# A change to a kernel

A Trainium2 kernel in Tile. Each change is traced through the code before it is run; then its result is given, and at the end why.

## The inputs

From the reference program:

~~~python
D_MODEL = 1024
BATCH = 1
SEQ = 256
DEPTH = 2
HEAD_DIM = 64
EPS = 1e-6
S5_WIDTH = 256
S5_GROUP = 16
S5_GROUPS = S5_WIDTH // S5_GROUP
S5_STATE = 64
CONV_WIDTH = D_MODEL - S5_WIDTH
CONV_HEADS = CONV_WIDTH // HEAD_DIM
CONV_K = 3
IN_EVEN = S5_WIDTH + 3 * CONV_WIDTH
MOBA_HEADS = 4
NSA_HEADS = 12
NSA_KV_HEADS = 2
NSA_GROUP = NSA_HEADS // NSA_KV_HEADS
MOBA_W = MOBA_HEADS * HEAD_DIM
NSA_W = NSA_HEADS * HEAD_DIM
KV_W = NSA_KV_HEADS * HEAD_DIM
IN_ODD = 3 * MOBA_W + NSA_W + 6 * KV_W + 3 * NSA_HEADS
MOBA_BLOCK = 256
MOBA_TOPK = 3
CMP_BLOCK = 32
CMP_STRIDE = 16
CMP_HIDDEN = 256
SEL_BLOCK = 64
SEL_TOPK = 8
WINDOW = 512
Q_BLOCK = 64
FORCED_SCORE = 1e4
N_GROUPS = 4
EXPERTS_PER_GROUP = 4
N_EXPERTS = N_GROUPS * EXPERTS_PER_GROUP
EXPERT_TOPK = 2
EXPERT_FF = 256
kernel_name = 'hybrid_s5_conv_moba_nsa_hmoe'
~~~

The reference program's inputs, by name, type and shape:

~~~text
x: float32 [1, 256, 1024]
ev_norm_mix: float32 [1, 1024]
ev_w_in: float32 [1, 1024, 2560]
ev_w_out: float32 [1, 1024, 1024]
s5_lam_re: float32 [1, 16, 64]
s5_lam_im: float32 [1, 16, 64]
s5_log_dt: float32 [1, 16]
s5_b_re: float32 [1, 16, 64, 16]
s5_b_im: float32 [1, 16, 64, 16]
s5_c_re: float32 [1, 16, 16, 64]
s5_c_im: float32 [1, 16, 16, 64]
s5_d: float32 [1, 256]
s5_w_glu: float32 [1, 256, 256]
conv_w: float32 [1, 3, 768]
conv_b: float32 [1, 768]
od_norm_mix: float32 [1, 1024]
od_w_in: float32 [1, 1024, 2340]
od_w_out: float32 [1, 1024, 1024]
moba_q_norm: float32 [1, 64]
moba_k_norm: float32 [1, 64]
nsa_q_norm: float32 [1, 64]
nsa_kcmp_norm: float32 [1, 64]
nsa_ksel_norm: float32 [1, 64]
nsa_kwin_norm: float32 [1, 64]
cmp_pe_k: float32 [1, 32, 64]
cmp_w1_k: float32 [1, 2048, 256]
cmp_w2_k: float32 [1, 256, 64]
cmp_pe_v: float32 [1, 32, 64]
cmp_w1_v: float32 [1, 2048, 256]
cmp_w2_v: float32 [1, 256, 64]
moe_norm: float32 [2, 1024]
moe_w_group: float32 [2, 1024, 4]
moe_b_group: float32 [2, 4]
moe_w_expert: float32 [2, 1024, 16]
moe_b_expert: float32 [2, 16]
moe_w_gate: float32 [2, 16, 1024, 256]
moe_w_up: float32 [2, 16, 1024, 256]
moe_w_down: float32 [2, 16, 256, 1024]
~~~

## The kernel

This version passes the check below. Parts that the changes do not touch are left out, as marked.

~~~python
import math
from contextlib import ExitStack
import concourse.bass as bass
import concourse.tile as tile
from concourse import mybir
from concourse._compat import with_exitstack
F32 = mybir.dt.float32
F32R = mybir.dt.float32r
BF = mybir.dt.bfloat16
I32 = mybir.dt.int32
AF = mybir.ActivationFunctionType
OP = mybir.AluOpType
AX = mybir.AxisListType
EPS = 1e-6
RND = 12582912.0
LOG2E = 1.4426950408889634
LN2H, LN2L = 0.693359375, -2.12194440e-4
EXPC = (1 / 720, 1 / 120, 1 / 24, 1 / 6, 0.5, 1.0, 1.0)
NEG = -1e30
P = 128
_CST = {}
_SML = {}
_S5 = {}
def _table(d, items):
    o = 0
    for n, w in items:
        d[n] = (o, w)
        o += w
    return o
NCST = _table(_CST, [("tri", 128), ("iota", 64), ("cmask", 128), ("m01", 32), ("blk", 128), ("rep", 192), ("bm", 6),
                     ("least", 16), ("sel", 20)])
NSM0 = 8 * 3 + 12 + 32 + 128
NSML = _table(_SML, [("ldt", 8), ("lr", 8), ("li", 8), ("trig", 12), ("gcol", 32), ("ident", 128),
                     ("d", 2), ("cw", 18), ("cb", 6), ("gain", 6),
                     ("rb", 40), ("wr", 320), ("pe", 32), ("w2", 256)])
NS5 = _table(_S5, [("b", 256), ("c", 256), ("glu", 512)])
EV_SPLIT = 'vvvvvvvvvvvvvvvvvvvv'
EV_STEPS = '0000000001111111111221111000'
EV_CONV = 'vvvvvv'
OD_SPLIT = 'vvvvvvvvvvvvvvppvvpppvvppppppppppppp'
OD_ORDER = 'T0 S3 C1 M3 E2 Q V-1 D'
EV_OUT_POOL = ()
OD_OUT_POOL = (1, 3, 5, 9, 11, 13)
OD_WAIT = {1: 3, 3: 3, 4: 2, 5: 3, 6: 1, 7: 3}
FIX = 6
OD_SLABS = [(0, 512), (512, 292), (804, 512), (1316, 512), (1828, 512)]
@with_exitstack
def tile_trunk(ctx: ExitStack, tc: tile.TileContext, x, cst, sml, s5c, ev_w_in, ev_w_out, od_w_in, od_w_out,
               cw1k, cw1v, w_gate, w_up, w_down, out):
    nc = tc.nc
    pe, ve, ac, po, sy = nc.tensor, nc.vector, nc.scalar, nc.gpsimd, nc.sync
    cpool = ctx.enter_context(tc.tile_pool(name="consts", bufs=1))
    ring = ctx.enter_context(tc.tile_pool(name="ring", bufs=10))
    big = ctx.enter_context(tc.tile_pool(name="big", bufs=1))
    psum = ctx.enter_context(tc.tile_pool(name="psum", bufs=2, space=bass.MemoryType.PSUM))
    def ps(tag, shape, dt=F32):
        return psum.tile(shape, dt, name=tag, tag=tag, bufs={"acc": 3, "mm": 2, "tp": 2, "o": 1}[tag])
    ctx.enter_context(tc.manual_schedule())
    h = big.tile([P, 2, 1024], F32, name="h")
    S = cpool.tile([P, NSML], F32, name="sml")
    C = cpool.tile([P, NCST], F32, name="cst")
    sy.dma_start(S[:, :NSM0], sml[:, :NSM0])
    def load_x(f):
        v = slice(f * 512, (f + 1) * 512)
        sy.dma_start(h[:, :, v], x[:, v].rearrange("(t p) n -> p t n", p=P))
    load_x(0)
    def cs(n):
        o, w = _CST[n]
        return C[:, o:o + w]
    def sm(n):
        o, w = _SML[n]
        return S[:, o:o + w]
    ident = sm("ident")
    zero = cpool.tile([P, P], BF, name="zero")
    ve.memset(zero, 0.0)
    spare = cpool.tile([P, 1], F32, name="spare")
    ve.memset(spare, 1.0)
    gcol = sm("gcol").rearrange("p (i c) -> p i c", i=4)
    def slab():
        return ring.tile([P, 2048], F32, name="slab")
    def load_ev(i, parts=1):
        out = []
        for k in range(2):
            s = slab().rearrange("p (i n) -> p i n", i=2)
            n = 2 // parts
            for m in range(parts):
                o = 4 * i + 2 * k + m * n
                sy.dma_start(s[:, m * n:(m + 1) * n], ev_w_in[o:o + n].rearrange("i p n -> p i n"))
                if o == 0:
                    load_x(1)
            out += [s[:, m].rearrange("p (c n) -> p c n", c=8) for m in range(2)]
        return out
    def load_od(i):
        off, n = OD_SLABS[i]
        out = []
        for k in range(2):
            s = slab()[:, :4 * n]
            sy.dma_start(s, bass.AP(tensor=od_w_in.tensor, offset=od_w_in.offset + off * 1024 + k * 4 * n,
                                    ap=[[8 * n, P], [1, 4 * n]]))
            out.append(s.rearrange("p (c n) -> p c n", c=4))
        return out
    def load_out(src):
        out = []
        for k in range(4):
            s = slab().rearrange("p (c n) -> p c n", c=2)
            sy.dma_start(s, src[k * 2 * P:(k + 1) * 2 * P, :].rearrange("(c p) n -> p c n", p=P))
            out += [s[:, 0], s[:, 1]]
        return out
    def expert(w, l, e):
        return w[l, e] if isinstance(e, int) else w[l, bass.ds(e, 1)].rearrange("o a b -> (o a) b")
    def load_expert(l, e, s=None):
        return [load_half(l, e, m, slab() if s is None else s[m]) for m in range(2)]
    def load_half(l, e, m, s):
        v = s.rearrange("p (k c n) -> p k c n", k=2, c=4)
        for k, w in enumerate((w_gate, w_up)):
            sy.dma_start(v[:, k], expert(w, l, e).rearrange("(p c) f -> p c f", c=8)[:, 4 * m:4 * m + 4])
        return v
    def load_down(l, es):
        out = []
        for e in es:
            s = slab().rearrange("p (c n) -> p c n", c=2)
            sy.dma_start(s, expert(w_down, l, e).rearrange("(p c) d -> p c d", c=2))
            out.append(s)
        return out
    MAGIC = float(0x5F3759DF)
    half = [slice(0, 64), slice(64, 128)]
    def rsq2(pool, y, v, shape, eng=None):
        e = eng or ve
        t = [pool.tile(list(shape), F32, name=f"rsq{i}_{len(shape)}_{shape[-1]}", bufs=2) for i in range(2)]
# ... lines 130 to 139 left out
    def sumsq(ss, t):
        junk = big.tile([P, 1024], BF, name="junk")
        ac.activation(junk, h[:, t], AF.Square, accum_out=ss[:, t:t + 1])
    def rstd(ss, eng=None):
        rs = big.tile([P, 2], F32, name="rs", bufs=2)
        (eng or ve).tensor_scalar(ss, ss, 1.0 / 1024, EPS, op0=OP.mult, op1=OP.add)
        rsq2(big, rs, ss, (P, 2), eng)
        return rs
    def root_rstd(ss, rs):
        e = [big.tile([P, 2], F32, name=f"rt{i}", bufs=2) for i in range(2)]
        ve.scalar_tensor_tensor(ss[:, 0], ss[:, 1], 1.0 / 1024, ss[:, 0], op0=OP.mult, op1=OP.add)
        ac.activation(e[0], ss[:, 0], AF.Sqrt)
        yield
        ve.reciprocal(rs, e[0])
        ve.tensor_tensor(e[1], rs, rs, op=OP.mult)
        ve.scalar_tensor_tensor(e[1], e[1], -0.5, ss[:, 0], op0=OP.mult, op1=OP.mult)
        ve.scalar_tensor_tensor(rs, e[1], 1.5, rs, op0=OP.add, op1=OP.mult)
    def new_ss():
        return big.tile([P, 2], F32, name="ss", bufs=2)
    def split(hi, lo, src, eng=None):
        ac.activation(hi, src, AF.Copy)
        (eng or ve).tensor_tensor(lo, src, hi.bitcast(F32), op=OP.subtract)
    def copy(i, o, s):
        if i % 2:
            ac.activation(o, s, AF.Copy)
        else:
            ve.tensor_copy(o, s)
    def col(v, c):
        return v[:, c * P:(c + 1) * P]
    def h_T(i):
        xh = big.tile([P, 8, 256], F32R, name="xh")
        xl = big.tile([P, 8, 256], F32R, name="xl")
        def steps():
            for c0 in range(0, 8, 2):
                p = ps("acc", [P, 2, 2, P])
                for c in range(2):
                    for t in range(2):
                        pe.transpose(p[:, c, t], col(h[:, t], c0 + c), ident)
                for lo in range(2):
                    for c in range(2):
                        g = gcol[:, i, c0 + c:c0 + c + 1]
                        w = p[:, c].rearrange("p t n -> p (t n)")
                        if lo:
                            ve.scalar_tensor_tensor(xl[:, c0 + c], w, g, xh[:, c0 + c].bitcast(F32), op0=OP.mult,
                                                    op1=OP.subtract)
                        else:
                            ac.activation(xh[:, c0 + c], w, AF.Copy, scale=g)
                yield c0
        return xh, xl, steps()
    def warm(n):
        p = ps("tp", [P, 512])
        for _ in range(n):
            pe.matmul(p.rearrange("p (a n) -> p a n", a=4), zero, zero[:, None, :].to_broadcast([P, 4, P]), start=True,
                      stop=True)
    def late_consts():
        nonlocal identb, trib, cmaskb, onesb, wr
        identb = cpool.tile([P, P], BF, name="identb")
        po.tensor_copy(identb, ident)
        trib = cpool.tile([P, P], BF, name="trib")
        po.tensor_copy(trib, cs("tri"))
        cmaskb = cpool.tile([P, P], BF, name="cmaskb")
        po.tensor_copy(cmaskb, cs("cmask"))
        onesb = cpool.tile([P, P], BF, name="onesb")
        po.memset(onesb, 1.0)
# ... lines 204 to 209 left out
    def even():
        with tc.tile_pool(name="even", bufs=1, reuse_waits="tile") as sp:
            order = [("u", 0), ("u", 1)] + [(k, j) for j in range(6) for k in ("xc", "gc", "gb")]
            W, slabs = {}, {}
            def weights(i):
                if i < 20:
                    wh = sp.tile([P, 8, P], F32R, name="w", bufs=6)
                    wl = sp.tile([P, 8, P], F32R, name="w", bufs=6)
                    W[i] = [wh, wl]
                    if i:
                        parts(i, 0, 8)
            def parts(i, a, b):
                wh, wl = W[i][:2]
                split(wh[:, a:b], wl[:, a:b], slabs[i // 4][i % 4][:, a:b], po if EV_SPLIT[i] == 'p' else ve)
            s5 = S5(sp)
            s5.first()
            slabs[0] = load_ev(0, 2)
            s5.load()
            s5.tail = s5.prep()
            next(s5.tail)
            slabs[1] = load_ev(1)
            sy.dma_start(S[:, NSM0:], sml[:, NSM0:])
# ... lines 232 to 238 left out
            def mm(i, c0, c1):
                if c0 == 0:
                    W[i].append(ps("mm" if i > 1 else "acc", [P, 256]))
                wh, wl, p = W[i]
                for n, (a, b) in enumerate(((wh, xh), (wh, xl), (wl, xh))):
                    for c in range(c0, c1):
                        pe.matmul(p, a[:, c], b[:, c], start=(c == 0 and n == 0), stop=(c == 7 and n == 2))
                return p
# ... lines 247 to 258 left out
            sumsq(ss, 1)
            rs = rstd(ss)
            rB = sp.tile([P, 2, 256], F32, name="rB")
            yh = big.tile([P, 8, 256], F32R, name="yh")
            yl = big.tile([P, 8, 256], F32R, name="yl")
            uT = sp.tile([P, 2, 256], F32, name="uT")
            z = sp.tile([P, 258], F32, name="z")
            ve.memset(z[:, 0:2], 0.0)
            st = {}
            tt = ve.tensor_tensor
            steps = s5.steps(yh, yl)
            at = {i: int(EV_STEPS[i]) for i in range(20)}
            dense = None
            for i, (k, j) in enumerate(order):
# ... lines 273 to 275 left out
                if k == "u":
                    st[j] = p
                    if j:
                        pr = ps("tp", [P, 256])
                        for t in range(2):
                            pe.transpose(pr[:, t * P:(t + 1) * P], rs[:, t:t + 1].to_broadcast([P, P]), ident)
                        ac.activation(rB[:, 0], pr, AF.Copy)
                        ac.activation(rB[:, 1], pr, AF.Square)
                        for t in range(2):
                            tt(uT[:, t], st[t], rB[:, 0], op=OP.mult)
                        s5.shuffle(uT)
                        slabs[4] = load_ev(4)
                        wo = load_out(ev_w_out)
                elif k == "xc":
                    st["xc"] = sp.tile([P, 256], F32, name="xc")
                    tt(st["xc"], p, rB[:, 1], op=OP.mult)
                elif k == "gc":
                    tt(z[:, 2:], p, st["xc"], op=OP.mult)
                    cv = sp.tile([P, 256], F32, name="cv")
                    cw, cb = sm("cw").rearrange("p (k j) -> p k j", k=3), sm("cb")
                    ac.activation(cv, z[:, 0:256], AF.Identity, scale=cw[:, 0, j:j + 1], bias=cb[:, j:j + 1])
                    ve.scalar_tensor_tensor(cv, z[:, 1:257], cw[:, 1, j:j + 1], cv, op0=OP.mult, op1=OP.add)
                    ve.scalar_tensor_tensor(cv, z[:, 2:258], cw[:, 2, j:j + 1], cv, op0=OP.mult, op1=OP.add)
                    (po if EV_CONV[j] == 'p' else ve).tensor_tensor(cv, cv, rB[:, 0], op=OP.mult)
                    st["cv"] = cv
                else:
                    y = sp.tile([P, 256], F32, name="yb", tag="xc")
                    tt(y, p, st["cv"], op=OP.mult)
                    split(yh[:, 2 + j], yl[:, 2 + j], y)
                if i == 17:
                    dense = Dense(lambda: sp.tile([P, 1024], F32R, name="w", bufs=6), 1024,
                                  [((2 + i) % 8, wo[i], 0) for i in range(8)], yh, yl, EV_OUT_POOL)
                if i > 17:
                    dense.weights(2)
                for _ in range(at.get(i, 0)):
                    next(steps)
            go = lambda n: [next(steps) for _ in range(n)]
            bank = {(t, f): ps("o" if t * f else "acc", [P, 512]) for t in range(2) for f in range(2)}
            hooks = {i: (lambda i=i: go(int(EV_STEPS[20 + i]))) for i in range(8)}
            dense.run(0, 8, bank, 2, hooks, 2, 2, router_in)
    class Dense:
        def __init__(s, alloc, n, units, yh, yl, pool):
            s.alloc, s.n, s.units, s.yh, s.yl, s.pool, s.W, s.done = alloc, n, units, yh, yl, pool, {}, 0
        def weights(s, k):
            while s.done < min(k, len(s.units)):
                _, v, o = s.units[s.done]
                wh, wl = s.alloc(), s.alloc()
                ac.activation(wh, v[:, o:o + s.n], AF.Copy)
                (po if s.done in s.pool else ve).tensor_tensor(wl, v[:, o:o + s.n], wh.bitcast(F32), op=OP.subtract)
                s.W[s.done] = wh, wl
                s.done += 1
        def mm(s, i, t, acc, first, last, fs=None):
            c = s.units[i][0]
            wh, wl = s.W[i]
            for m, (a, b) in enumerate(((s.yh, wh), (s.yl, wh), (s.yh, wl))):
                for f in fs or range(s.n // 512):
                    pe.matmul(acc[t, f], a[:, c, t * P:(t + 1) * P], b[:, f * 512:(f + 1) * 512],
                              start=(first and m == 0), stop=(last and m == 2))
        def run(s, i0, i1, acc, ahead, hooks, tail, n_last, last):
            for i in range(i0, i1 - tail):
                s.weights(i + ahead)
                if i in hooks:
                    hooks[i]()
                for t in range(2):
                    s.mm(i, t, acc, i == i0, i == i1 - 1)
            s.weights(i1)
            ac.activation(spare, spare, AF.Sqrt)
            fs = range(s.n // 512)
            for t, bank in [(0, fs)] + [(1, [f]) for f in fs]:
                for i in range(i1 - tail, i1):
                    if t and bank[0] == fs[-1] and i == i1 - n_last:
                        last()
                    s.mm(i, t, acc, i == i0, i == i1 - 1, bank)
                for f in bank:
                    s.add(t, f, acc)
        def add(s, t, f, acc):
            o = s.units[-1][2] if s.n == 512 else f * 512
            v = h[:, t, o:o + 512]
            ve.tensor_tensor(v, v, acc[t, f], op=OP.add)
            if not t or o < 512:
                half_sum(t, o // 512)
            if not t and o:
                x_in["xh"] = big.tile([P, 2, 8, P], F32R, name="xhm", tag="xh")
                first_part(0)
    class S5:
        def __init__(s, sp):
            s.sp = sp
        def first(s):
            sp = s.sp
            s.T = T = lambda n, shape=(P, 8), dt=F32: sp.tile(list(shape), dt, name=n)
# ... lines 366 to 379 left out
                ve.memset(s.rc[:, i, 1:2], c1)
            ve.memset(s.one[:, 0:1], -1.0)
            ve.memset(s.one[:, 1:2], 0.0)
            s.Bk = T("s5Bk", (P, 8, 4, 32))
            s.Z = [T(f"s5Z{i}", (P, 2, 8, 32)) for i in range(2)]
            s.mt = T("s5mt", (P, 8, 64))
            s.Cb = T("s5Cb", (P, 2, 8, 32))
            po.memset(s.Cb, 0.0)
            po.memset(s.Bk, 0.0)
            for v in s.Z:
                po.memset(v, 0.0)
            po.memset(s.mt, 0.0)
            s.dt = T("s5dt")
            r, n, bits, o = T("s5r0"), T("s5n0"), T("s5b0", dt=I32), s.dt
            ts, stt = ve.tensor_scalar, ve.scalar_tensor_tensor
            ve.tensor_copy(s.co[:, 2:, 1:3], sm("trig").rearrange("p (k i) -> p k i", i=2))
            ts(r, sm("ldt"), -150.0, 150.0, op0=OP.max, op1=OP.min)
            ts(n, r, LOG2E, RND, op0=OP.mult, op1=OP.add)
            ts(n, n, -RND, None, op0=OP.add)
# ... lines 399 to 410 left out
            ve.tensor_tensor(s.den, s.den, t3, op=OP.add)
            ve.reciprocal(s.den, s.den)
        def load(s):
            s.cw = s.sp.tile([P, NS5], F32, name="s5c")
            sy.dma_start(s.cw, s5c)
            s.glu = s.cw[:, _S5["glu"][0]:][:, :_S5["glu"][1]]
        def prep(s):
            T = s.T
            v2 = lambda n: s.cw[:, _S5[n][0]:_S5[n][0] + _S5[n][1]].rearrange("p (r a h) -> p r a h", r=2, a=8)
            ts, tt = po.tensor_scalar, po.tensor_tensor
            lr, li, den = sm("lr"), sm("li"), s.den
            o = _SML["lr"][0]
            lam = S[:, o:o + 16].rearrange("p (i a) -> p i a", i=2)
            b2 = lambda v: v[:, None, :].to_broadcast([P, 2, 8])
            rc = lambda i: s.rc[:, i, :, None].to_broadcast([P, 2, 8])
            co = lambda k: s.co[:, k, :, None].to_broadcast([P, 3, 8])
            W = T("s5W", (P, 4, 8))
            v, th, n, q = W[:, 0:4:3], W[:, 3], T("s5n", (P, 2, 8)), T("s5q", (P, 2, 8))
# ... lines 429 to 433 left out
            for i in range(1, 5):
                tt(q, n, rc(i), op=OP.mult)
                tt(v, v, q, op=OP.subtract)
            tt(W[:, 1:3], b2(th), b2(th), op=OP.mult)
            f = T("s5p", (P, 3, 8))
# ... lines 439 to 453 left out
            ts(ab, m, 0.0, 2.0, op0=OP.max, op1=OP.mult)
            tt(ab, ab, m, op=OP.subtract)
            ts(cq, ab, -1.0, 1.0, op0=OP.mult, op1=OP.add)
            ts(sq, ab, -1.0, 2.0, op0=OP.mult, op1=OP.add)
# ... lines 458 to 461 left out
            tt(y2, f[:, 1:3], b2(sq), op=OP.mult)
            tt(U[:, 0], y1[:, 1], y2[:, 0], op=OP.subtract)
            tt(U[:, 1], y1[:, 0], y2[:, 1], op=OP.add)
            s.A = A = T("s5A", (P, 4, 2, 8))
# ... lines 466 to 470 left out
            tt(fz[:, 0], y1[:, 0], y2[:, 1], op=OP.add)
            tt(fz[:, 1], y1[:, 1], y2[:, 0], op=OP.subtract)
            tt(fz, fz, b2(den), op=OP.mult)
            def cmul(o, a, b):
                tt(y1, a, b2(b[:, 0]), op=OP.mult)
                tt(y2, a, b2(b[:, 1]), op=OP.mult)
                tt(o[:, 0], y1[:, 0], y2[:, 1], op=OP.subtract)
                tt(o[:, 1], y1[:, 1], y2[:, 0], op=OP.add)
            cmul(A[:, 1], A[:, 0], A[:, 0])
            b4 = lambda v: v[:, None, None, :].to_broadcast([P, 2, 2, 8])
            tt(x1, A[:, 0:2], b4(A[:, 1, 0]), op=OP.mult)
            tt(x2, A[:, 0:2], b4(A[:, 1, 1]), op=OP.mult)
            tt(A[:, 2:4, 0], x1[:, :, 0], x2[:, :, 1], op=OP.subtract)
            tt(A[:, 2:4, 1], x1[:, :, 1], x2[:, :, 0], op=OP.add)
            s.cc = v2("c")
            s.nci = T("s5nci", (P, 8, 16))
            ts(s.nci, s.cc[:, 1], -1.0, None, op0=OP.mult)
            w12 = s.sp.tile([P, 2, 4, 8, 16], F32, name="s5w", tag="s5X")
            w1, w2 = w12[:, 0], w12[:, 1]
            s.Bc = Bc = T("s5Bc", (P, 4, 2, 8, 16))
            b, bf = v2("b"), lambda c: c[:, None, :, None].to_broadcast([P, 2, 8, 16])
            tt(w1[:, 0:2], b, bf(fz[:, 0]), op=OP.mult)
            tt(w2[:, 0:2], b, bf(fz[:, 1]), op=OP.mult)
            tt(Bc[:, 0, 0], w1[:, 0], w2[:, 1], op=OP.subtract)
            tt(Bc[:, 0, 1], w1[:, 1], w2[:, 0], op=OP.add)
            ak = lambda n, r: A[:, 0:n, r, :, None].to_broadcast([P, n, 8, 16])
            vk = lambda n, v: v[:, None].to_broadcast([P, n, 8, 16])
            for r in range(2):
                tt(w1[:, 0:3], vk(3, Bc[:, 0, r]), ak(3, 0), op=OP.mult)
                tt(w2[:, 0:3], vk(3, Bc[:, 0, 1 - r]), ak(3, 1), op=OP.mult)
                tt(Bc[:, 1:4, r], w1[:, 0:3], w2[:, 0:3], op=OP.add if r else OP.subtract)
            E = T("s5E", (P, 2, 8, 64))
            U2 = T("s5U2", (P, 2, 8))
            cmul(U2, U, U)
            cmul(E[:, :, :, 0], U2, U2)
            e1, e2 = w1.rearrange("p k a h -> p (k a h)"), w2.rearrange("p k a h -> p (k a h)")
            n = 1
            while n < 64:
                g = min(n, 32)
                for j in range(0, n, g):
# ... lines 511 to 513 left out
                    tt(f2, E[:, :, :, j:j + g], last[1], op=OP.mult)
                    tt(E[:, 0, :, n + j:n + j + g], f1[:, 0], f2[:, 1], op=OP.subtract)
                    tt(E[:, 1, :, n + j:n + j + g], f1[:, 1], f2[:, 0], op=OP.add)
                n *= 2
# ... lines 518 to 527 left out
            tt(m2, mag, mag, op=OP.mult)
            tt(m2, m2, m2, op=OP.mult)
            po.tensor_copy(s.mt[:, :, 1:], m2[:, :, None].to_broadcast([P, 8, 63]))
            yield
            s.Oc = Oc = s.sp.tile([P, 4, 2, 8, 16], F32, name="s5Oc", tag="s5Bc")
            for r, (i, j) in enumerate(((s.cc[:, 0], s.nci), (s.nci, s.cc[:, 0]))):
                tt(w1, vk(4, i), ak(4, 0), op=OP.mult)
                tt(w2, vk(4, j), ak(4, 1), op=OP.mult)
                tt(Oc[:, :, r], w1, w2, op=OP.subtract if r else OP.add)
        def shuffle(s, uT):
            sp = s.sp
            s.uT = uT
            uS = sp.tile([P, 2, 4, 64], F32, name="uS")
            ve.tensor_copy(uS, uT.rearrange("p i (c s) -> p i s c", s=4))
            s.u4 = u4 = sp.tile([P, 9, 64], F32, name="u4")
            ve.memset(u4[:, 8], 0.0)
            for k in range(4):
                for m in range(4):
                    sy.dma_start(u4[32 * k:32 * k + 32, m:8:4], uS[32 * m:32 * m + 32, :, 3 - k])
        def spread(s, v, i):
            Z = s.Z[i % 2]
            for q in range(2):
                sl, o = slice(64 * q, 64 * q + 64), slice(16 * q, 16 * q + 16)
                copy(1, Z[sl, :, :, o].rearrange("p r a h -> p (r a) h"), v[sl].rearrange("p r a h -> p (r a) h"))
            return Z
        def steps(s, yh, yl):
# ... lines 554 to 556 left out
            def rows(r):
                for q in range(2):
                    sl, o = slice(64 * q, 64 * q + 64), slice(16 * q, 16 * q + 16)
                    copy(q, s.Bk[sl, :, :, o], s.Bc[sl, :, r].rearrange("p k a h -> p a k h"))
            rows(0)
            for q in range(2):
                sl, o = slice(64 * q, 64 * q + 64), slice(16 * q, 16 * q + 16)
                copy(1, Cb[sl, 0, :, o], s.cc[sl, 0])
                copy(1, Cb[sl, 1, :, o], s.nci[sl])
            yield
            s.ET = T("s5ET", (P, 2, 8, P))
            for r in range(2):
                for a0 in (0, 4):
                    p = ps("tp", [P, 4, P])
                    for a in range(4):
                        pe.transpose(p[:, a], s.Bk[:, a0 + a].rearrange("p k h -> p (k h)"), ident)
                    ac.activation(s.ET[:, r, a0:a0 + 4], p, AF.Copy)
                if r == 0:
                    rows(1)
# ... lines 576 to 580 left out
                    pe.matmul(banks[r][a // 4][:, a % 4], s.ET[:, r, a], u4[:, a * 64:a * 64 + P], start=True, stop=True)
            D = sp.tile([P, 2, 8, 64], F32, name="s5D", tag="s5Bk")
            t12 = sp.tile([P, 2, 2, 8, 64], F32, name="s5t", tag="s5ET")
            for r in range(2):
                for i in range(2):
                    ac.activation(D[:, r, 4 * i:4 * i + 4], banks[r][i][:, :, 0:64], AF.Copy)
            s.K = T("s5K", (P, 2, 4, P))
            Z = [s.spread(s.Bc[:, l], l) for l in range(2)]
            yield
            pk = [ps("tp", [P, 4, P]) for _ in range(2)]
            def lag(l):
                for i in range(2):
                    f = lambda v: v[:, 4 * i:4 * i + 4].rearrange("p a h -> p (a h)")
                    pe.matmul(pk[i][:, l], f(Z[l][:, 0]), f(Cb[:, 0]), start=True, stop=False)
                    pe.matmul(pk[i][:, l], f(Z[l][:, 1]), f(Cb[:, 1]), start=False, stop=True)
            for l in range(2):
                lag(l)
            Z += [s.spread(s.Bc[:, l], l) for l in (2, 3)]
            yield
            for l in (2, 3):
                lag(l)
            for i in range(2):
                tt(s.K[:, i], pk[i], cs("blk")[:, None, :].to_broadcast([P, 4, P]), op=OP.mult)
                ve.scalar_tensor_tensor(s.K[:, i, 0], ident, sm("d")[:, i:i + 1], s.K[:, i, 0],
                                        op0=OP.mult, op1=OP.add)
            next(s.tail, None)
            yield
            turn = lambda o, v, r: tt(o, v, s.E[:, r:r + 1].to_broadcast([P, 2, 8, 64]), op=OP.mult)
            turn(t12[:, 0], D, 0)
            yield
            turn(t12[:, 1], D, 1)
            yield
            tt(D[:, 0], t12[:, 0, 0], t12[:, 1, 1], op=OP.add)
            tt(D[:, 1], t12[:, 0, 1], t12[:, 1, 0], op=OP.subtract)
            yield
            flat = lambda v: v.rearrange("p a c -> p (a c)")
            for r in range(2):
                ve.tensor_tensor_scan(flat(t12[:, 0, r]), flat(s.mt), flat(D[:, r]), 0.0, op0=OP.mult, op1=OP.add)
                yield
            X = T("s5X", (P, 2, 8, 65))
# ... lines 621 to 624 left out
            yield
            tt(X[:, 0, :, 1:], D[:, 0], t12[:, 1, 1], op=OP.subtract)
            tt(X[:, 1, :, 1:], D[:, 1], t12[:, 1, 0], op=OP.add)
            yield
            Z = [s.spread(s.Oc[:, t], t) for t in range(2)]
            yield
            u = s.uT.rearrange("p i (c s) -> p i s c", s=4)
            p = [ps("tp", [P, 4, 64]) for _ in range(2)]
            def out(t):
                for i in range(2):
                    for r in range(2):
                        for m in range(4):
                            sl = slice(32 * m, 32 * m + 32)
                            pe.matmul(p[i][sl, t], Z[t][:, r, 4 * i + m], X[:, r, 4 * i + m, 0:64],
                                      start=False, stop=True, skip_group_check=True, tile_position=(0, 32 * m))
            for i in range(2):
# ... lines 641 to 643 left out
            for t in range(2):
                out(t)
            Z += [s.spread(s.Oc[:, t], t) for t in (2, 3)]
            yield
            for t in (2, 3):
                out(t)
            yT = sp.tile([P, 2, 256], F32, name="s5yT", tag="uS")
# ... lines 651 to 654 left out
            for m in range(2):
                p = ps("tp", [P, 256])
                for k in range(2):
                    pe.matmul(p, glu[:, k, m * P:(m + 1) * P], yT[:, k], start=(k == 0), stop=(k == 1))
                sg = sp.tile([P, 256], F32, name="s5g", tag=f"s5Z{m}")
                ac.activation(sg, p, AF.Sigmoid)
                tt(sg, sg, yT[:, m], op=OP.mult)
                split(yh[:, m], yl[:, m], sg)
            yield
    def odd():
        with tc.tile_pool(name="odd", bufs=1, reuse_waits="tile") as sp:
            T = lambda n, shape, dt=F32, bufs=1, tag=None: sp.tile(list(shape), dt, name=n, bufs=bufs, tag=tag or n)
            tt, ts, tr, stt = ve.tensor_tensor, ve.tensor_scalar, ve.tensor_reduce, ve.scalar_tensor_tensor
            gk_m, gkc, gks, gkw = [sm("gain")[:, i:i + 1] for i in (1, 3, 4, 5)]
            slabs = {0: load_od(0), 2: load_od(2)}
            w1 = []
            for src in (cw1k, cw1v):
                w1.append([])
                for k in range(2):
                    s = slab().rearrange("p (j n) -> p j n", j=8)
                    sy.dma_start(s, src[k * 1024:(k + 1) * 1024, :].rearrange("(j p) n -> p j n", p=P))
                    w1[-1].append(s)
            slabs[1] = load_od(1)
            jobs = []
            def work():
                for j in list(jobs):
                    if next(j, jobs) is jobs:
                        jobs.remove(j)
            pieces = [(0, 0, 256), (0, 256, 256), (1, 0, 292), (2, 0, 256), (2, 256, 256), (3, 0, 256), (3, 256, 256),
                      (4, 0, 256), (4, 256, 256)]
            order = (0, 1, 3, 2, 4, 5, 7, 6, 8)
            W, acc, after = {}, {}, {}
            wtile = lambda: T("w", (P, 584), F32R, 7)
            nq = 0
            def prep(q):
                if q < 36:
                    s, o, n = pieces[order[q // 4]]
                    if s not in slabs:
                        slabs[s] = load_od(s)
                    v = slabs[s][q % 4 // 2][:, 2 * (q % 2):2 * (q % 2) + 2, o:o + n]
                    w = [wtile()[:, :2 * n].rearrange("p (c n) -> p c n", c=2) for _ in range(2)]
                    split(w[0], w[1], v, po if OD_SPLIT[q] == 'p' else ve)
                    W[q] = w
# ... lines 698 to 706 left out
                            acc[i] = [ps("acc", [P, 512])[:, :n] for _ in range(2)]
# ... lines 708 to 720 left out
            def quanta(n):
                for _ in range(n):
                    quantum()
            fl = big.tile([P, 2, 16, 64], F32, name="fl", tag="yh")
# ... lines 725 to 728 left out
            for c in more:
# ... lines 730 to 733 left out
                if c < 4:
                    sumsq(ss, c // 2)
            rs = rstd(ss, po)
            heads = lambda v: v.rearrange("p (h d) -> p h d", h=4)
            def head_rms(i):
                sq = T("sq", (P, 2, 4, 64), tag="hn", bufs=3)
                s, r = T("hss", (P, 2, 4), bufs=2), T("hrs", (P, 2, 4), bufs=2)
                for t in range(2):
                    ac.activation(sq[:, t], heads(acc[i][t]), AF.Square, scale=rs[:, t:t + 1])
                tr(s[:, :, :, None], sq, axis=AX.X, op=OP.add)
                po.tensor_scalar(s, s, 1.0 / 64, EPS, op0=OP.mult, op1=OP.add)
                rsq2(sp, r, s, (P, 2, 4), po)
                po.tensor_tensor(r, r, rs[:, :, None].to_broadcast([P, 2, 4]), op=OP.mult)
                return r
            kS = [T(f"kS{m}", (P, 2, 2, 256), F32R) for m in range(2)]
            kmS = [T(f"kmS{m}", (P, 4, 256), F32R) for m in range(2)]
            def keys(i):
# ... lines 751 to 753 left out
                N = []
# ... lines 755 to 761 left out
                for k in range(2):
                    p = ps("tp", [P, 2, 2, P])
                    for hd in range(2):
                        for t in range(2):
                            pe.transpose(p[:, hd, t], N[k][:, t, hd].rearrange("p c d -> p (c d)"), ident)
                    v = p.rearrange("p h t n -> p h (t n)")
                    if i == 1:
                        (o, lo), g = [s[:, :, k] for s in kS], (gks, gkw)[k]
                    else:
                        (o, lo), g = [s[:, 2 * k:2 * k + 2] for s in kmS], gk_m
                    ac.activation(o, v, AF.Copy, scale=g)
                    stt(lo, v, g, o.bitcast(F32), op0=OP.mult, op1=OP.subtract)
                    yield
# ... lines 775 to 787 left out
                p = ps("tp", [P, 2, 2, P])
# ... lines 789 to 803 left out
            def plain_values(i):
                o = vm if i == 8 else vsw.rearrange("p t b n -> p t (b n)")
                for t in range(2):
                    ac.activation(o[:, t], acc[i][t][:, 0:256], AF.Copy, scale=rs[:, t:t + 1])
                if i == 2:
                    for t in range(2):
                        ac.activation(gates[:, t].rearrange("p b k g -> p (b k g)"), acc[2][t][:, 256:292], AF.Sigmoid,
                                      scale=rs[:, t:t + 1])
                yield
            E = big.tile([P, 2048], F32, name="early", tag="yl")
# ... lines 814 to 828 left out
                    p = ps("tp", [P, 2, 2, P])
# ... lines 830 to 841 left out
                p = ps("tp", [P, 2, P])
# ... lines 843 to 846 left out
                p = ps("tp", [P, P])
# ... lines 848 to 858 left out
                p = ps("tp", [P, 512])
# ... lines 860 to 884 left out
                    p = ps("acc", [P, 512])
# ... lines 886 to 912 left out
                p = ps("tp", [P, 2, 2, P])
# ... lines 914 to 922 left out
            U = [{} for _ in units]
            ready = set()
            O = {}
            def shape(u):
                g, t, k = units[u]
                if g > 5:
                    return [(0, 0), (1, 0)], 256, (t + 1) * P
                if t == 0:
                    return [(0, 0), (0, 1), (1, 0), (1, 1)], P, P
                return [(k, 0), (k, 1)], 256, 256
# ... lines 933 to 948 left out
            def maxima(u):
                parts, w, nk = shape(u)
                mx = U[u]["m"] = T("mx", (P, 4), bufs=3)[:, :len(parts)]
                tr(mx[:, :, None], U[u]["s"].rearrange("p (q n) -> p q n", n=w)[:, :, :nk], axis=AX.X, op=OP.max,
                   negate=True)
            def exps(u):
                parts, w, nk = shape(u)
                su, pr = T("su", (P, 4), bufs=3)[:, :len(parts)], T("pr", (P, 512), bufs=3)
                for q in range(len(parts)):
                    ac.activation(pr[:, q * nk:(q + 1) * nk], U[u]["s"][:, q * w:q * w + nk], AF.Exp,
                                  bias=U[u]["m"][:, q:q + 1], accum_out=su[:, q:q + 1])
                U[u].update(su=su, pr=pr)
# ... lines 961 to 976 left out
            def turned(u):
                parts, w, nk = shape(u)
                n = len(parts) * nk
                p, pT = ps("tp", [P, 512]), T("pT", (P, 512), bufs=3)
                for c in range(n // P):
                    pe.transpose(p[:, c * P:(c + 1) * P], U[u]["pr"][:, c * P:(c + 1) * P], ident)
                ac.activation(pT[:, :n], p[:, :n], AF.Copy)
                U[u]["pT"] = pT
# ... lines 985 to 1024 left out
            yh = big.tile([P, 8, 256], F32R, name="yh")
            yl = big.tile([P, 8, 256], F32R, name="yl")
# ... lines 1027 to 1057 left out
            high = {(t, 0): ps("acc", [P, 512]) for t in range(2)}
            dense.run(8, 16, high, 3, {}, 3, 1, router_in)
    x_in = {}
    def turn_h(t, c0, n, tag, eng):
        q = ps(tag, [P, 4, P])[:, :n]
        for c in range(n):
            pe.transpose(q[:, c], col(h[:, t], c0 + c), ident)
        copy(eng, x_in["xT"][:, c0:c0 + n, t * P:(t + 1) * P], q)
    def half_sum(t, f):
        if t + f == 0:
            x_in["ss"] = big.tile([P, 2, 2], F32, name="ssm")
        junk = big.tile([P, 1024], BF, name="junk")
        ac.activation(junk[:, :512], h[:, t, f * 512:(f + 1) * 512], AF.Square, accum_out=x_in["ss"][:, f, t:t + 1])
    def first_part(t):
        ac.activation(x_in["xh"][:, t], h[:, t].rearrange("k (c p) -> k c p", c=8), AF.Copy)
    def router_in():
        x_in["xT"] = big.tile([P, 8, 256], F32, name="xT", tag="xl")
        turn_h(0, 0, 4, "mm", 0)
    def moe(l, out_of):
        with tc.tile_pool(name=f"moe{l}", bufs=1, reuse_waits="tile") as sp:
            T = lambda n, shape, dt=F32, bufs=1: sp.tile(list(shape), dt, name=n, bufs=bufs)
# ... lines 1079 to 1082 left out
            L = T("L", (P, 2, 20))
            rb = sm("rb").rearrange("p (l n) -> p l n", l=2)[:, l]
            pT = T("pT", (P, 2, P))
            xl = big.tile([P, 2, 8, P], F32R, name="xlm", tag="yh")
            def lo(t, e):
                v = h[:, t].rearrange("k (c p) -> k c p", c=8)
                e.tensor_tensor(xl[:, t], v, xh[:, t].bitcast(F32), op=OP.subtract)
            def logits(t):
                part = ps("acc", [P, P])
                for c in range(8):
                    o, g = 20 * (8 * l + c), 32 * (c % 4)
                    pe.matmul(part[g:g + 32], wr[:, o:o + 32], xT[:, c, t * P:(t + 1) * P], start=(c < 4), stop=(c > 3),
                              tile_position=(0, g))
                copy(t, pT[:, t], part)
# ... lines 1097 to 1105 left out
            rs = big.tile([P, 2], F32, name="rs", bufs=2)
# ... lines 1107 to 1113 left out
                p = ps("tp", [P, 20])
# ... lines 1115 to 1130 left out
            M = T("M", (P, 2, 4, 4), BF)
# ... lines 1132 to 1147 left out
            def places(a, b):
                n, w = b - a, 64 if a < 12 else 32
                o = 64 * a if a < 12 else 768 + 32 * (a - 12)
                for t in range(2):
                    v = sl[:, t, a:b] if a < FIX else sd[:, t, a - FIX:b - FIX]
                    tt(Pm[:, t, o:o + n * w].rearrange("p (e s) -> p e s", e=n), v[:, :, None].to_broadcast([P, n, w]),
                       cs("iota")[:, None, 0:w].to_broadcast([P, n, w]), op=OP.is_equal)
            def turned(o, v):
                x = T("turned", (P, 2, nd, nd))
                tt(x, Q[:, None].to_broadcast([P, 2, nd, nd]), v[:, :, None, :].to_broadcast([P, 2, nd, nd]), op=OP.mult)
                tr(o[:, :, :, None], x, axis=AX.X, op=OP.add)
# ... lines 1159 to 1210 left out
            PT = T("PT", (P, 7, 2, P), F32R)
# ... lines 1212 to 1214 left out
                p = ps("tp", [P, 512])
# ... lines 1216 to 1234 left out
                p = [ps("tp", [P, 2, 256])[:, :, :n_] for c in range(c0, c1, 2)]
# ... lines 1236 to 1247 left out
            def ptrans(g):
                p = ps("tp", [P, 2, 2, P])
                n = 2 if g < 3 else 1
                for jj in range(n):
                    for t in range(2):
                        pe.transpose(p[:, jj, t], pair(t, 2 * g + jj).bitcast(F32), ident)
                ac.activation(PT[:, 2 * g:2 * g + n], p[:, :n], AF.Copy)
            wgu, wd, pgu, ys = {}, {}, {}, {}
            who = {}
            def of(j):
                if j not in who:
                    a, b = (2 * j, 2 * j + 2) if j < 6 else (12, 16)
                    who[j] = [i if i < FIX else nc.values_load(ids[0:1, i - FIX:i - FIX + 1], min_val=FIX, max_val=15,
                                                               engines=(mybir.EngineType.SP,)) for i in range(a, b)]
                return who[j]
# ... lines 1263 to 1276 left out
            def downs(j):
                wd[j] = load_down(l, of(j))
            def up(j, c0=0, c1=8):
                if c0 == 0:
                    pgu[j] = ps("mm", [P, 2, 256])
                p = pgu[j]
                n = len(wgu[j])
                w = P // n
                for c in range(c0, c1):
                    for k in range(n):
                        o = P * (j % 2) + w * k
                        pe.matmul(p[w * k:w * k + w], xgs[j // 2][:, c, o:o + w], wgu[j][k][c // 4][:, :, c % 4],
                                  start=(c == 0), stop=(c == 7), tile_position=(0, w * k))
            def act(j):
                p = pgu.pop(j)
                si = T("si", (P, 256), bufs=2)
                ac.activation(si, p[:, 0], AF.Silu, scale=rsl[:, j:j + 1])
                a = T("act", (P, 2, P), bufs=2)
                ve.scalar_tensor_tensor(a, p[:, 1].rearrange("k (p c) -> k c p", c=2), gs[:, j:j + 1],
                                        si.rearrange("k (p c) -> k c p", c=2), op0=OP.mult, op1=OP.mult)
                return a
            def turn(j, a):
                pt = ps("tp", [P, 2, P])
                for c in range(2):
                    pe.transpose(pt[:, c], a[:, c], ident)
                aT = T("aT", (P, 2, P), bufs=2)
                ve.tensor_copy(aT, pt)
                return aT
            def down(j, f):
                if f == 0:
                    ys[j] = [big.tile([P, 2, 512], F32R, name=n + "p", tag=n) for n in ("xl", "yl")]
                py = ps("acc" if f else "o", [P, 512])
                n = len(wd[j])
                w = P // n
                for c in range(2):
                    for k in range(n):
                        v = slice(w * k, w * k + w)
                        pe.matmul(py[v], aT[:, c, v], wd[j][k][:, c, f * 512:(f + 1) * 512],
                                  start=(c == 0), stop=(c == 1), tile_position=(0, w * k))
                split(ys[j][0][:, f], ys[j][1][:, f], py)
            def scatter(j, f, q=None, first=True, last=True):
                yh, yl = ys[j]
                q = q or [ps("acc", [P, 512]) for t in range(2)]
                for n, v in enumerate((yh, yl)):
                    for t in range(2):
                        pe.matmul(q[t], PT[:, j, t], v[:, f], start=(first and n == 0), stop=(last and n == 1))
                for t in range(2 * last):
                    v = h[:, t, f * 512:(f + 1) * 512]
                    tt(v, v, q[t], op=OP.add)
                    if out_of and j == 6:
                        sy.dma_start(out[t * P:(t + 1) * P, f * 512:(f + 1) * 512], v)
                return q
# ... lines 1329 to 1379 left out
    def overflow(sp, l, xT, sl, Gf, rs, xfree):
        T = lambda n, shape, dt=F32, bufs=1: sp.tile(list(shape), dt, name=n, bufs=bufs)
        tt = ve.tensor_tensor
        G2 = T("G2", (P, 2, 16))
        ve.scalar_tensor_tensor(G2, sl, 65.0, Gf, op0=OP.is_ge, op1=OP.mult)
# ... lines 1385 to 1387 left out
        with tc.For_i(0, 16, 1) as e:
            fw = [big.tile([P, 2048], F32, name="fw0", tag="yl"), xfree.rearrange("p c n -> p (c n)")]
# ... lines 1390 to 1393 left out
                p = ps("acc", [P, 2, 256])
# ... lines 1395 to 1404 left out
                pt = ps("tp", [P, 2, P])
# ... lines 1406 to 1410 left out
            fd = big.tile([P, 2048], F32, name="fd", tag="yl")
# ... lines 1412 to 1414 left out
                    py = ps("acc", [P, 512])
# ... lines 1416 to 1424 left out
def _layout(i):
# ... lines 1426 to 1430 left out
    def hid(v):
        return v.reshape(*v.shape[:-1], P, 8).swapaxes(-1, -2).reshape(v.shape)
    def put(a, table, name, v):
        o, w = table[name]
        a[:, o:o + w] = np.asarray(v, z).reshape(P, w)
# ... lines 1436 to 1460 left out
    put(sml, _SML, "gain", np.stack([np.tile(f[n_][0], 2) for n_ in (
# ... lines 1462 to 1489 left out
def kernel(**inputs):
# ... lines 1491 to 1495 left out
    for name, a in _layout(inputs).items():
        a = np.ascontiguousarray(a)
        arrays[f"in_{name}_dram"] = a
        args.append(nc.dram_tensor(f"in_{name}_dram", a.shape, mybir.dt.from_np(a.dtype), kind="ExternalInput").ap())
    args.append(nc.dram_tensor("out_0_dram", (256, 1024), F32, kind="ExternalOutput").ap())
# ... lines 1501 to 1505 left out
~~~

## The check

Each version is built for the chip and then run in the instruction-level simulator with its race detector on. The run must end, and the outputs must be finite and agree with the reference within bounds. A version can fail by a data race, a semaphore race, a deadlock, NaN or inf, wrong values, a read of memory that it has not written, or a refusal by the build. The simulator fills memory that was never written with NaN and refuses most reads of bytes that still belong to an earlier tile. Tile gives a tile its slot at its first write; tiles of one tag take their slots in the order in which the code first writes them, while other ready work may be reordered; a deadlock over slots is found when the kernel is built. The race detector takes semaphore waits and drains, with what follows from them, as order. Queue order serves between TensorE's matmuls and transposes, except in the row-tile case below; on another engine it does not order a compute instruction's write after an earlier compute instruction's read, whatever the distance. It also counts as data races, when nothing orders them, two engines on one PSUM bank and 32-partition quadrant, reads included; two matmuls from different row tiles of one tiling mode into one bank and quadrant; and two Pool instructions in which different Q7 cores both read or both write the same 16 partitions, the cores being counted from each operand's start partition. A wait on an engine's compute instruction covers its earlier compute instructions. Most reads of SBUF or PSUM bytes last written under another tensor's name are refused, padding included.

## Change 1, to the kernel above

~~~diff
--- before.py
+++ after.py
@@ -35,8 +35,7 @@
                      ("rb", 40), ("wr", 320), ("pe", 32), ("w2", 256)])
 NS5 = _table(_S5, [("b", 256), ("c", 256), ("glu", 512)])
 EV_SPLIT = 'vvvvvvvvvvvvvvvvvvvv'
-EV_STEPS = '0000000001111111111221111000'
-EV_CONV = 'vvvvvv'
+EV_STEPS = '0000000000111111010122212100'
 OD_SPLIT = 'vvvvvvvvvvvvvvppvvpppvvppppppppppppp'
 OD_ORDER = 'T0 S3 C1 M3 E2 Q V-1 D'
 EV_OUT_POOL = ()
@@ -281,6 +280,13 @@
                             pe.transpose(pr[:, t * P:(t + 1) * P], rs[:, t:t + 1].to_broadcast([P, P]), ident)
                         ac.activation(rB[:, 0], pr, AF.Copy)
                         ac.activation(rB[:, 1], pr, AF.Square)
+                        inv = sp.tile([P, 2], F32, name="inv")
+                        ve.reciprocal(inv, rs)
+                        pr = ps("tp", [P, 256])
+                        for t in range(2):
+                            pe.transpose(pr[:, t * P:(t + 1) * P], inv[:, t:t + 1].to_broadcast([P, P]), ident)
+                        s5.rms = big.tile([P, 512], F32, name="rms", tag="junk")[:, :256]
+                        ac.activation(s5.rms, pr, AF.Copy)
                         for t in range(2):
                             tt(uT[:, t], st[t], rB[:, 0], op=OP.mult)
                         s5.shuffle(uT)
@@ -296,7 +302,6 @@
                     ac.activation(cv, z[:, 0:256], AF.Identity, scale=cw[:, 0, j:j + 1], bias=cb[:, j:j + 1])
                     ve.scalar_tensor_tensor(cv, z[:, 1:257], cw[:, 1, j:j + 1], cv, op0=OP.mult, op1=OP.add)
                     ve.scalar_tensor_tensor(cv, z[:, 2:258], cw[:, 2, j:j + 1], cv, op0=OP.mult, op1=OP.add)
-                    (po if EV_CONV[j] == 'p' else ve).tensor_tensor(cv, cv, rB[:, 0], op=OP.mult)
                     st["cv"] = cv
                 else:
                     y = sp.tile([P, 256], F32, name="yb", tag="xc")
@@ -304,7 +309,7 @@
                     split(yh[:, 2 + j], yl[:, 2 + j], y)
                 if i == 17:
                     dense = Dense(lambda: sp.tile([P, 1024], F32R, name="w", bufs=6), 1024,
-                                  [((2 + i) % 8, wo[i], 0) for i in range(8)], yh, yl, EV_OUT_POOL)
+                                  [((2 + i) % 8, wo[i], 0) for i in range(8)], yh, yl, EV_OUT_POOL, rs)
                 if i > 17:
                     dense.weights(2)
                 for _ in range(at.get(i, 0)):
@@ -314,8 +319,9 @@
             hooks = {i: (lambda i=i: go(int(EV_STEPS[20 + i]))) for i in range(8)}
             dense.run(0, 8, bank, 2, hooks, 2, 2, router_in)
     class Dense:
-        def __init__(s, alloc, n, units, yh, yl, pool):
+        def __init__(s, alloc, n, units, yh, yl, pool, scale=None):
             s.alloc, s.n, s.units, s.yh, s.yl, s.pool, s.W, s.done = alloc, n, units, yh, yl, pool, {}, 0
+            s.scale = scale
         def weights(s, k):
             while s.done < min(k, len(s.units)):
                 _, v, o = s.units[s.done]
@@ -351,7 +357,10 @@
         def add(s, t, f, acc):
             o = s.units[-1][2] if s.n == 512 else f * 512
             v = h[:, t, o:o + 512]
-            ve.tensor_tensor(v, v, acc[t, f], op=OP.add)
+            if s.scale is None:
+                ve.tensor_tensor(v, v, acc[t, f], op=OP.add)
+            else:
+                ve.scalar_tensor_tensor(v, acc[t, f], s.scale[:, t:t + 1], v, op0=OP.mult, op1=OP.add)
             if not t or o < 512:
                 half_sum(t, o // 512)
             if not t and o:
@@ -383,12 +392,14 @@
             s.Bk = T("s5Bk", (P, 8, 4, 32))
             s.Z = [T(f"s5Z{i}", (P, 2, 8, 32)) for i in range(2)]
             s.mt = T("s5mt", (P, 8, 64))
+            s.K = T("s5K", (P, 2, 4, P))
             s.Cb = T("s5Cb", (P, 2, 8, 32))
             po.memset(s.Cb, 0.0)
             po.memset(s.Bk, 0.0)
             for v in s.Z:
                 po.memset(v, 0.0)
             po.memset(s.mt, 0.0)
+            po.memset(s.K, 0.0)
             s.dt = T("s5dt")
             r, n, bits, o = T("s5r0"), T("s5n0"), T("s5b0", dt=I32), s.dt
             ts, stt = ve.tensor_scalar, ve.scalar_tensor_tensor
@@ -531,9 +542,12 @@
             yield
             s.Oc = Oc = s.sp.tile([P, 4, 2, 8, 16], F32, name="s5Oc", tag="s5Bc")
             for r, (i, j) in enumerate(((s.cc[:, 0], s.nci), (s.nci, s.cc[:, 0]))):
-                tt(w1, vk(4, i), ak(4, 0), op=OP.mult)
-                tt(w2, vk(4, j), ak(4, 1), op=OP.mult)
-                tt(Oc[:, :, r], w1, w2, op=OP.subtract if r else OP.add)
+                for k in (0, 2):
+                    v = slice(k, k + 2)
+                    a2 = lambda n: A[:, v, n, :, None].to_broadcast([P, 2, 8, 16])
+                    tt(w1[:, v], vk(2, i), a2(0), op=OP.mult)
+                    tt(w2[:, v], vk(2, j), a2(1), op=OP.mult)
+                    tt(Oc[:, v, r], w1[:, v], w2[:, v], op=OP.subtract if r else OP.add)
         def shuffle(s, uT):
             sp = s.sp
             s.uT = uT
@@ -584,7 +598,6 @@
             for r in range(2):
                 for i in range(2):
                     ac.activation(D[:, r, 4 * i:4 * i + 4], banks[r][i][:, :, 0:64], AF.Copy)
-            s.K = T("s5K", (P, 2, 4, P))
             Z = [s.spread(s.Bc[:, l], l) for l in range(2)]
             yield
             pk = [ps("tp", [P, 4, P]) for _ in range(2)]
@@ -600,7 +613,9 @@
             for l in (2, 3):
                 lag(l)
             for i in range(2):
-                tt(s.K[:, i], pk[i], cs("blk")[:, None, :].to_broadcast([P, 4, P]), op=OP.mult)
+                for m in range(4):
+                    sl = slice(32 * m, 32 * m + 32)
+                    ac.activation(s.K[sl, i, :, sl], pk[i][sl, :, sl], AF.Copy)
                 ve.scalar_tensor_tensor(s.K[:, i, 0], ident, sm("d")[:, i:i + 1], s.K[:, i, 0],
                                         op0=OP.mult, op1=OP.add)
             next(s.tail, None)
@@ -659,6 +674,7 @@
                 sg = sp.tile([P, 256], F32, name="s5g", tag=f"s5Z{m}")
                 ac.activation(sg, p, AF.Sigmoid)
                 tt(sg, sg, yT[:, m], op=OP.mult)
+                tt(sg, sg, s.rms, op=OP.mult)
                 split(yh[:, m], yl[:, m], sg)
             yield
     def odd():
~~~

### Trace

1. Hunks, in the diff's order.
   - `EV_STEPS` gets a new string and `EV_CONV` goes. This moves S5 steps between loop trips and Dense hooks.
   - At `u`, j=1: a new `inv` tile [P,2] in `sp`, a second `ps("tp", [P, 256])`, and `s5.rms` in `big` under tag `junk`.
   - The `cv *= rB[:, 0]` instruction is removed.
   - `Dense` takes `scale` (`rs` for even, None by default), and `add` uses `scalar_tensor_tensor` with `rs[:, t:t+1]`.
   - `s.K` is allocated in `first` and zeroed on Pool; its allocation in `steps` is removed.
   - `Oc` is built in k-halves 0:2 and 2:4.
   - The `blk` multiply into `s.K` becomes eight ScalarE copies of 32x32 blocks.
   - `sg` is multiplied by `s.rms` before its split.

2. Step count. The old string is 9 zeros, 10 ones, `22`, `1111`, `000`: 28 characters, sum 18. The new one is 10 zeros, 6 ones, `0101`, `22212100`: 28 characters, sum 6+2+10 = 18. New positions: trips 10 to 15 run steps 1 to 6, trip 17 step 7, trip 19 step 8. Hooks 0 to 5 run 2, 2, 2, 1, 2, 1, which is steps 9 to 18. Does a hook with work go unrun? `for i in range(i0, i1 - tail)` is 0 to 5, and characters 26 and 27 are 0. All 18 calls still happen, as many as before, so the generator reaches the same place.

3. Does Dense read S5 columns before step 18 writes them? Units are `((2 + i) % 8, wo[i], 0)`, so units 0 to 5 read c = 2 to 7, and units 6 and 7 read c = 0 and 1. Those two are in the tail, issued after hook 5. Columns 2 to 7 come from the convolution trips, the last at i=19. Every column is written first.

4. PSUM under the shift. Steps 9 to 12 used to run before `bank = {...}` took three `acc` and one `o`; now they run after. Do they take `acc` or `o`? Visible yields: one after Cb, one after the ET/banks/D work, two for lags, two for `turn`, one for the D combination, two for scans, two for X, one for spread, one for out 0-1, one final; some yields are in left-out lines. At most four more yields are needed to reach 18. The four-bank product `banks[r][a // 4]` precedes `D`, the second visible yield; even with all hidden yields ahead of it, it would be finished by step 6, at trip 15. `banks`' tags are in left-out lines and are not guessed. After that the visible allocations are only `tp`: `pk` two, out's `p` two, then the GLU's. Dense's banks are `acc` and `o`, and `router_in` uses `mm`. The moved steps do not wait on a bank held by Dense.

5. `junk` slot. The old tile is 1024 x 2 = 2048 bytes; `rms` is 512 x 4 = 2048 bytes, so the tag does not grow. Order of first writes: `sumsq(ss, 1)` before the loop, `rms` at i=1, then `half_sum`'s `junk` in `add`. Could `half_sum` be written before the last read of `rms`, which would be a deadlock? The last read is `tt(sg, sg, s.rms, ...)` at step 18, hook 5; `s.add` is called only in the tail loop after it. Only `[:, :256]` of `rms` is written, and that slice is all that is kept. The next tile waits on a DVE read issued earlier, so no cycle forms.

6. `inv` and the second `pr`. `ve.reciprocal(inv, rs)` reads `rs`, already written by `rstd` and already read for the first transpose. `inv[:, t:t + 1].to_broadcast([P, P])` through the PE gives out[i, j] = inv[j], so `rms` holds 1/r along tokens, the layout of `sg` [P, 256]. Rebinding `pr` comes after both ScalarE reads of the first one are issued. `tp` has two slots, and the third user waits only for earlier readers. `inv` costs 8 bytes plus padding; a space total cannot be formed.

7. Does the algebra hold? `h_T` applies only `gcol`, so projections lack r. `xc * r²` times raw `gc` gives the true product. Conv plus bias is then true, and raw `gb` times it lacks exactly one r. Before, `cv * rB[:, 0]` supplied it. Now the y columns lack r, and `add` computes `acc * rs[:, t] + h`. The output row is token t*128+p, and `rs[p, t]` is that token. The S5 columns were complete; times 1/r and then r they are unchanged. The bias lies inside `cv` before the scaling, so it scales alike. Linear output makes the move exact apart from rounding.

8. Legality and life of the new `add`. One PSUM tensor input (`acc`), one SBUF tensor, one [P,1] SBUF scalar, SBUF output. The Trainium skill's PSUM page limits VectorE to one PSUM tensor input and exempts pointer scalars, so it is allowed. `rs` has two buffers; the visible next allocation of that tag is in `moe`, which takes the second slot, and a third follows only after even's adds. Odd's Dense constructor is in left-out lines, but the default None keeps its old path.

9. `s.K`. Writes: `po.memset(s.K, 0.0)`, then ScalarE to `s.K[sl, i, :, sl]`, then the VectorE diagonal add over `s.K[:, i, 0]`. All bytes of each read are written under `s5K`. Starts 0, 32, 64, 96 serve both input and output, the shape is [32, 4, 32], and the free step stays inside the row. The eight copies come after `lag(2)` and `lag(3)`, in tiles Tile tracks, so TensorE is not writing those banks then.

10. Is a 32-block mask equal to `blk`, whose contents `_layout` (left out) sets? Columns of `pk[i]` are (a, h) with h = 16q + channel. `spread` puts Z only at partitions 64q, columns 16q; `Cb` likewise, and both are zeroed by Pool first. Contracting over partitions, q ≠ q' yields exact zero inside a 32-block. Only a ≠ a' must be masked, and those are the entries outside the 32-blocks. A mask of ones in 16- or 32-blocks gives the same K; a scale hidden in `blk` cannot be seen, though its name and use point to a mask.

11. `Oc` halves. `A[:, v, n, :, None]` is [P,2,8,1], broadcast to [P,2,8,16]; `vk(2, i)`, `w1[:, v]` and `Oc[:, v, r]` have that shape. For r=0, k=0 covers 0,1 and k=2 covers 2,3; r=1 repeats. The late-bound `v` in `a2` is used inside its own trip, and the rebound `v` of `prep` has no later printed use. All Pool operands start at partition 0, so the cores hold the same partitions in each, and reuse of `w1` across r is a dependency Tile tracks.

12. Removed lines. The `cv` multiply was in place, so `tt(y, p, st["cv"])` now depends on the previous DVE `scalar_tensor_tensor`, again tracked. The only printed use of `EV_CONV` goes with it.

13. Weighing. No certain fault appears. The remaining doubts are `blk`'s values, the tags of `banks` and the unseen yields. The riskiest new access is `s5.rms` in the `junk` slot; it closes on `for i in range(i0, i1 - tail)`, which puts step 18 before any `s.add`. The forecast is that this version should pass.

Verdict before the run: it passes the check (chance of passing: 87 in 100).

### Result

The version passed the check. It also gave the right result on a Trainium2 chip.

## Why change 1 passed

A near version read memory that it had not written, or went out of bounds:

~~~text
RuntimeError: Attempt to read data for sbuf tensor yh_405 (id: 71) accessed memory that's uninitialized
~~~

From that version to this one:

~~~diff
--- before.py
+++ after.py
@@ -36,5 +36,5 @@
 NS5 = _table(_S5, [("b", 256), ("c", 256), ("glu", 512)])
 EV_SPLIT = 'vvvvvvvvvvvvvvvvvvvv'
-EV_STEPS = '0000000000111111010122211100'
+EV_STEPS = '0000000000111111010122212100'
 OD_SPLIT = 'vvvvvvvvvvvvvvppvvpppvvppppppppppppp'
 OD_ORDER = 'T0 S3 C1 M3 E2 Q V-1 D'
~~~

The easiest place to break is the schedule of the S5 generator. Its last segment holds `split(yh[:, m], yl[:, m], sg)`, the only printed writer of columns 0 and 1 of the even `yh`. Dense reads them through `((2 + i) % 8, wo[i], 0)`: units 6 and 7 give c = 0 and 1, both in the tail after hooks 0 to 5.

The line that keeps this right is `EV_STEPS = '0000000000111111010122212100'`. Trips 10 to 19 make 8 calls and hooks 0 to 5 make 2+2+2+1+2+1 = 10, so 18 in all, the same as the old string. The last call falls in hook 5.

The near version has `22211100`: 2+2+2+1+1+1 = 9, so 17 calls. Its message, uninitialized memory in `yh_405`, fits the eighteenth segment never running. The message names no instruction; the reader is likely the first Dense matmul of unit 6, since `(s.yh, wh)` comes first.

The deciding rule is a checker rule: the simulator refuses most reads of SBUF or PSUM bytes that were never written, a matmul's read of `yh` here among them. The 18 calls come from the code, and the near run confirms that 17 are too few.

The trace in hindsight. The forecast was right. Steps 2 and 3 decided it: the count of 18 and units 6 and 7 reading after hook 5. 

Step 4 rested partly on left-out yields. It counted 14 visible ones and said "At most four more yields are needed to reach 18"; the near run's failure after 17 calls supports that the last segment needs the eighteenth, so likely exactly four are unseen. The tags of `banks` were left open there. Step 10 left the values of `blk` open, and its printed argument that a 32-block mask is equivalent is confirmed by agreement with the reference here and on the chip. The pass also settles the `rms` slot in step 5.

To carry over. When a string redistributes generator calls among loop trips and hooks, sum it against the old one and find the call that runs the generator's last segment. Then check that this call comes before the first read of what that segment writes.
